# A change to a kernel

A Trainium2 kernel in Tile. Each change is traced through the code before it is run; then its result is given, and at the end why.

## The inputs

From the reference program:

~~~python
D_MODEL = 1024
BATCH = 1
SEQ = 256
DEPTH = 1
CHUNK = 64
Q_BLOCK = 128
MEM_LEN = 256
MEM_HEADS = 4
MEM_DIM = D_MODEL // MEM_HEADS
FOX_DIM = 64
FOX_W = D_MODEL // 4
FOX_HEADS = FOX_W // FOX_DIM
DIFF_QK_DIM = 32
DIFF_V_DIM = 2 * DIFF_QK_DIM
DIFF_W = D_MODEL // 4
DIFF_HEADS = DIFF_W // DIFF_V_DIM
HGRN_DIM = 128
HGRN_W = D_MODEL - FOX_W - DIFF_W
HGRN_HEADS = HGRN_W // HGRN_DIM
MIX_W = FOX_W + DIFF_W + HGRN_W
IN_SIZES = (FOX_W, FOX_W, FOX_W, FOX_HEADS, DIFF_W, DIFF_W, DIFF_W, HGRN_W, HGRN_W, HGRN_W, HGRN_W)
IN_W = sum(IN_SIZES)
N_EXPERTS = 16
N_GROUPS = 4
EXPERTS_PER_GROUP = N_EXPERTS // N_GROUPS
TOP_K = 2
EXPERT_FF = D_MODEL // 2
ALPHA = (2 * DEPTH) ** 0.25
BETA = (8 * DEPTH) ** -0.25
LN_EPS = 1e-5
kernel_name = 'hybrid_fox_diff_hgrn2_moe_encoder'
_drawn_inputs = setup_inputs
def setup_inputs(seed: int = 0) -> dict:
    key = jax.random.key(seed)
    ks = jax.random.split(key, 26)
    f32 = jnp.float32
    def nrm(k, shape, scale):
        return jax.random.normal(k, shape, f32) * scale
    d = D_MODEL
    return {
        'x': nrm(ks[0], (BATCH, SEQ, d), 1.0),
        'mem': nrm(ks[1], (BATCH, MEM_LEN, d), 1.0),
        'ln_in_g': 1.0 + nrm(ks[2], (d,), 0.02),
        'ln_in_b': nrm(ks[3], (d,), 0.02),
        'w_in': nrm(ks[4], (DEPTH, d, IN_W), d ** -0.5),
        'fox_fb': jax.random.uniform(ks[5], (DEPTH, FOX_HEADS), f32, 1.0, 3.0),
        'lam_q1': nrm(ks[6], (DEPTH, DIFF_QK_DIM), 0.1),
        'lam_k1': nrm(ks[7], (DEPTH, DIFF_QK_DIM), 0.1),
        'lam_q2': nrm(ks[8], (DEPTH, DIFF_QK_DIM), 0.1),
        'lam_k2': nrm(ks[9], (DEPTH, DIFF_QK_DIM), 0.1),
        'diff_norm_g': 1.0 + nrm(ks[10], (DEPTH, DIFF_V_DIM), 0.02),
        'hgrn_lb': nrm(ks[11], (DEPTH, HGRN_W), 0.1),
        'hgrn_norm_g': 1.0 + nrm(ks[12], (DEPTH, HGRN_DIM), 0.02),
        'w_out': nrm(ks[13], (DEPTH, MIX_W, d), BETA * MIX_W ** -0.5),
        'mem_wq': nrm(ks[14], (DEPTH, d, d), d ** -0.5),
        'mem_wk': nrm(ks[15], (DEPTH, d, d), d ** -0.5),
        'mem_wv': nrm(ks[16], (DEPTH, d, d), d ** -0.5),
        'mem_wo': nrm(ks[17], (DEPTH, d, d), BETA * d ** -0.5),
        'router_w': nrm(ks[18], (d, N_EXPERTS), d ** -0.5),
        'router_b': nrm(ks[19], (N_EXPERTS,), 0.01),
        'w1': nrm(ks[20], (DEPTH, N_EXPERTS, d, EXPERT_FF), d ** -0.5),
        'w3': nrm(ks[21], (DEPTH, N_EXPERTS, d, EXPERT_FF), d ** -0.5),
        'w2': nrm(ks[22], (DEPTH, N_EXPERTS, EXPERT_FF, d), BETA * EXPERT_FF ** -0.5),
        'ln_g': 1.0 + nrm(ks[23], (DEPTH, 3, d), 0.02),
        'ln_b': nrm(ks[24], (DEPTH, 3, d), 0.02),
    }
def setup_inputs(seed=0):
    import zlib
    import numpy as np
    out = dict(_drawn_inputs(seed))
    spreads = {}
    factors = {'lam_q1': 2.692,
     'lam_k1': 2.687,
     'lam_k2': 8.0,
     'diff_norm_g': 3.487,
     'hgrn_norm_g': 3.507}
    for name, (base, spread) in spreads.items():
        noise = np.random.default_rng([zlib.crc32(name.encode()), seed]).standard_normal(out[name].shape)
        drawn = base * np.exp(spread * noise) if base else spread * noise
        out[name] = jnp.asarray(drawn.astype(out[name].dtype))
    for name, factor in factors.items():
        out[name] = (out[name] * factor).astype(out[name].dtype)
    return out
~~~

## The kernel

This version passes the check below. Parts that the changes do not touch are left out, as marked.

~~~python
import math
from contextlib import ExitStack
import concourse.bass as bass
import concourse.tile as tile
from concourse import mybir
from concourse.masks import make_identity
from concourse._compat import with_exitstack
F32 = mybir.dt.float32
F32R = mybir.dt.float32r
BF = mybir.dt.bfloat16
I32 = mybir.dt.int32
AF = mybir.ActivationFunctionType
OP = mybir.AluOpType
AX = mybir.AxisListType
PSUM = bass.MemoryType.PSUM
P = 128
T = 256
D = 1024
KT = 8
NE = 16
FF = 512
CAP = 64
ALPHA = 2.0 ** 0.25
IALPHA = 1.0 / ALPHA
EPS = 1e-5
LAM_INIT = 0.2
NEG = -1e30
# ... lines 28 to 34 stand in the diff
    ctx: ExitStack,
    tc: tile.TileContext,
    x, mem, ln_in_g, ln_in_b, w_in, fox_fb, lam_q1, lam_k1, lam_q2, lam_k2,
    diff_norm_g, hgrn_norm_g, w_out, mem_wq, mem_wk, mem_wv, mem_wo,
    router_w, router_b, w1, w3, w2, ln_g, ln_b,
    out,
    dbg=None,
):
    nc = tc.nc
    V, S, G, TE = nc.vector, nc.scalar, nc.gpsimd, nc.tensor
    def tap(name, ap):
        if dbg is not None and name in dbg:
# ... lines 47 to 53 left out
    const = ctx.enter_context(tc.tile_pool(name="const", bufs=1))
    small = ctx.enter_context(tc.tile_pool(name="small", bufs=3))
    keep = ctx.enter_context(tc.tile_pool(name="keep", bufs=1))
    ringa = ctx.enter_context(tc.tile_pool(name="ringa", bufs=1))
    ps_ctx = ExitStack()
    pp_ = ps_ctx.enter_context(tc.tile_pool(name="pp", bufs=1, space=PSUM))
    pools = [None]
    ws = ctx.enter_context(tc.tile_pool(name="ws", bufs=1))
    xa = ctx.enter_context(tc.tile_pool(name="xa", bufs=1))
    mix_ctx = ExitStack()
    mix = mix_ctx.enter_context(tc.tile_pool(name="mix", bufs=1, side="right"))
    NA, NB_ = 3, 8
    cnt = [0]
    class Ring:
        def __init__(self, slots):
            self.slots, self.pos = slots, 0
        def next(self, n=SLOT):
            pool, tag, bufs = self.slots[self.pos % len(self.slots)]
            self.pos += 1
            cnt[0] += 1
            return pool.tile([P, n], F32, tag=tag, name=f"w_{cnt[0]}", bufs=bufs)
    class Slots:
# ... lines 76 to 79 left out
        def get(self, name):
# ... lines 81 to 83 left out
            cnt[0] += 1
            t = self.pool.tile(self.shape, self.dt, tag=tag, name=f"{name}_{cnt[0]}", bufs=1)
# ... lines 86 to 93 left out
        def put(self, t):
            self.free.append(self.held.pop(id(t))[0])
    b1 = Slots(pp_, "b1", 2, [P, 512])
    b2 = Slots(pp_, "b2", 2, [P, 1024])
    bj = Slots(pp_, "bj", 2, [P, 512])
    x4 = Slots(mix, "x4", 2, [P, 1024])
    ring = Ring([(ringa, f"wa{i}", 1) for i in range(NA)])
    def t8(tag, dt=F32):
        cnt[0] += 1
        return xa.tile([P, KT, T], dt, tag=f"t8{tag}", name=f"t8{tag}_{cnt[0]}", bufs=1)
    def sm(shape, name, dt=F32, bufs=3):
        cnt[0] += 1
        return small.tile(shape, dt, tag=f"sm_{'_'.join(map(str, shape))}_{dt}", name=f"{name}_{cnt[0]}", bufs=bufs)
# ... lines 107 to 115 stand in the diff
        nc.sync.dma_start(mt[:, tb, :], mem[tb * P:(tb + 1) * P, :])
    rows0 = []
    for i, a in enumerate((ln_in_g, ln_in_b)):
        rows0.append(x4.get(f"row{i}"))
        S.dma_start(rows0[i][0:1, :], a.unsqueeze(0))
    def load_w(src, c0, n, parts=1):
        t = ring.next()
        tv = t[:, :KT * n].rearrange("p (k n) -> p k n", k=KT)
        sv = src[:, c0:c0 + n].rearrange("(k p) n -> p k n", p=P)
        for i in range(parts):
            k = slice(i * KT // parts, (i + 1) * KT // parts)
            nc.sync.dma_start(tv[:, k, :], sv[:, k, :])
        return t, n
    S.preload_act_table_set("natural_log_exp_and_others")
    ident = const.tile([P, P], F32, tag="ident", name="ident")
    make_identity(nc, ident)
    epsc = const.tile([P, 2], F32, tag="epsc", name="epsc")
    G.memset(epsc[:, 0:1], EPS)
    G.memset(epsc[:, 1:2], EPS * IALPHA * IALPHA)
    gb0 = ws.tile([P, 2, D], F32, tag="act", name="gb0", bufs=1)
    for i in range(2):
        G.partition_broadcast(gb0[:, i, :], rows0[i][0:1, :])
        x4.put(rows0[i])
    def load_gb(ln, t):
        gb = t.rearrange("p (a d) -> p a d", a=2)
        for i, a in enumerate((ln_g, ln_b)):
            nc.sync.dma_start(gb[:, i, :], a[0, ln:ln + 1, :].to_broadcast([P, D]))
        return gb
    def rsqrt(dst, v, eps_ap, eps, n, beside=None):
        l = sm([P, n], "rs_l")
        S.activation(l, v, AF.Ln, bias=eps_ap)
        S.activation(dst, l, AF.Exp, scale=-0.5)
# ... lines 148 to 150 left out
        V.scalar_tensor_tensor(a, v, eps, dst, op0=OP.add, op1=OP.mult)
        V.tensor_mul(a, a, dst)
        V.tensor_scalar(a, a, -0.5, 1.5, op0=OP.mult, op1=OP.add)
        V.tensor_mul(dst, dst, a)
    def ln_rows(dst, z, st, gb, eps_i, eps, then=None):
        mv = sm([P, 2], "mv")
        V.bn_aggr(mv, st)
        r = sm([P, 1], "rstd")
        def first(half):
            c = slice(512 * half, 512 * half + 512)
            zc = z[half] if isinstance(z, list) else z[:, c]
            V.scalar_tensor_tensor(dst[:, c], zc, mv[:, 0:1], gb[:, 0, c], op0=OP.subtract, op1=OP.mult)
        rsqrt(r, mv[:, 1:2], epsc[:, eps_i:eps_i + 1], eps, 1, lambda: first(0))
        for half in range(2):
            c = slice(512 * half, 512 * half + 512)
            if half:
                first(1)
            V.scalar_tensor_tensor(dst[:, c], dst[:, c], r, gb[:, 1, c], op0=OP.mult, op1=OP.add)
# ... lines 169 to 171 left out
    def do_split(full, a):
        hi, lo = a
        S.copy(hi, full)
        V.tensor_sub(lo, full, hi.bitcast(F32))
    def to_T(src, tb, a=None, full=None, ps=b1):
        c0, c1 = tb * P, (tb + 1) * P
        pss = []
        for half in range(2):
            o = ps1("tr") if pools[0] else (yield from ps.need("tr"))
            for k in range(4):
                kt = 4 * half + k
                TE.transpose(o[:, k * P:(k + 1) * P], src[:, kt * P:(kt + 1) * P], ident)
            pss.append(o)
        yield
        for half, o in enumerate(pss):
# ... lines 187 to 190 left out
            elif half == 0:
                S.copy(full[:, k0:k1, c0:c1], i)
            else:
                V.tensor_copy(full[:, k0:k1, c0:c1], i)
            if not pools[0]:
                ps.put(o)
    def split_w(j, half):
        t, n = j.w
        if half == 0:
            cnt[0] += 1
            i = n_split[0] // 2 % 2
            j.ws = tuple(ws.tile([P, SLOT], F32R, tag=f"{tag}{i}", name=f"{tag}_{cnt[0]}", bufs=1) for tag in ("wh", "wl"))
        sl = slice(half * 4 * n, (half + 1) * 4 * n)
        S.copy(j.ws[0][:, sl], t[:, sl])
        on(f"wl.{j.key}.{half}", V).tensor_sub(j.ws[1][:, sl], t[:, sl], j.ws[0][:, sl].bitcast(F32))
    def parts(j):
        return tuple(a[:, :KT * j.n].rearrange("p (k n) -> p k n", k=KT) for a in j.ws)
    def proj_a(o, w, cb, a):
        wh, wl = w
        ah, al = a
        c = slice(cb * P, (cb + 1) * P)
        for kt in range(KT):
            TE.matmul(o, wh[:, kt, c], ah[:, kt, :], start=(kt == 0), stop=False)
            TE.matmul(o, wh[:, kt, c], al[:, kt, :], start=False, stop=False)
        for kt in range(KT):
            TE.matmul(o, wl[:, kt, c], ah[:, kt, :], start=False, stop=(kt == KT - 1))
    def proj_b(o, w, tb, a, part=range(KT), first=True, last=True):
        wh, wl = w
        ah, al = a
        c = slice(tb * P, (tb + 1) * P)
        for n, kt in enumerate(part):
            TE.matmul(o, ah[:, kt, c], wh[:, kt, :], start=(first and n == 0), stop=False)
            TE.matmul(o, al[:, kt, c], wh[:, kt, :], start=False, stop=False)
        for n, kt in enumerate(part):
            TE.matmul(o, ah[:, kt, c], wl[:, kt, :], start=False, stop=(last and n == len(part) - 1))
    PLACE = {}
    for eng, names in ((V, VECTOR), (S, SCALAR), (G, POOL)):
# ... lines 228 to 230 left out
    def copy(name, usual, dst, src):
        eng = on(name, usual)
        (eng.copy if eng is S else eng.tensor_copy)(dst, src)
# ... lines 234 to 236 left out
    class Halves:
        def __init__(self, lo, hi):
            self.t = lo, hi
        def __getitem__(self, i):
# ... lines 241 to 243 left out
            return self.t[k.start // 4][p, slice(k.start % 4, k.stop - k.start // 4 * 4), c]
    def act(dt=F32R):
        cnt[0] += 1
        return ws.tile([P, KT, T], dt, tag="act", name=f"act_{cnt[0]}", bufs=1)
    def act4(dt=F32R):
        cnt[0] += 1
        return ws.tile([P, 4, T], dt, tag="act4", name=f"act4_{cnt[0]}", bufs=2)
# ... lines 251 to 253 left out
        def __init__(self, name, src, c0, n, half, after=None):
# ... lines 255 to 270 left out
    def tick():
        todo = list(active)
        while todo:
            blocked, moved = [], False
            for g in todo:
                n = len(active)
                try:
                    if next(g) == WAIT:
                        blocked.append(g)
# ... lines 280 to 287 left out
    def run_half(half, beside=tick, first=False):
# ... lines 289 to 297 left out
        if half:
            j.after(j)
            done.add(j.name)
            n_run[0] += 1
    def run(n=1, extra=None, first=False):
        for _ in range(n):
# ... lines 304 to 313 left out
    def finish(g):
        for _ in g:
            pass
    def until(*names):
        while not all(n in done for n in names):
# ... lines 319 to 321 left out
    def job_a(name, src, c0, a, evac):
# ... lines 323 to 329 left out
        jobs.append(Job(name, src, c0, 256, half, after))
    def job_b(name, src, c0, a, evac):
# ... lines 332 to 338 left out
        jobs.append(Job(name, src, c0, 256, half, after))
    def to(name, eng, dst):
        return lambda ps: copy(name, eng, dst, ps)
# ... lines 342 to 344 left out
    memT = t8("D", F32R), t8("E", F32R)
# ... lines 346 to 351 left out
    dq = mix.tile([P, 2, T], F32, tag="dq", name="dq")
    dk = mix.tile([P, 2, T], F32, tag="dk", name="dk")
    dv = mix.tile([P, 2, 256], F32, tag="dv", name="dv")
    lf = mix.tile([P, 2, 4], F32, tag="lf", name="lf")
    h = keep.tile([P, 2, D], F32, tag="h", name="h")
# ... lines 357 to 363 left out
    def hf_chain(i, ps):
# ... lines 365 to 370 left out
        S.activation(e, e, AF.Exp, scale=-1.0)
        S.activation(e, e, AF.Ln, bias=1.0)
        yield
        V.scalar_tensor_tensor(l, psv, 0.0, e, op0=OP.min, op1=OP.subtract)
        V.scalar_tensor_tensor(e, psv, -1.0, l, op0=OP.mult, op1=OP.add)
# ... lines 376 to 378 left out
        V.tensor_tensor_scan(c.rearrange("p a t -> p (a t)"), ones_seg.rearrange("p a b -> p (a b)"),
                             l.rearrange("p a t -> p (a t)"), 0.0, op0=OP.mult, op1=OP.add)
        G.tensor_sub(hck[:, 2 * i:2 * i + 2, :], c, e)
        x4.put(t)
        done.add(f"hc{i}")
    def job_hf(i):
# ... lines 385 to 392 left out
        jobs.append(Job(f"hf{i}", w_in, 2052 + 256 * i, 256, half, after))
    def job_fv():
# ... lines 395 to 398 left out
        def after(j):
            for tb, ps in enumerate(j.pss):
                V.tensor_add(lf[:, tb, :], ps[:, 256:260], fb)
                copy("fv", V, fv[:, tb, :], ps[:, :256])
                bj.put(ps)
            fe = sm([P, 2, 4], "fe", bufs=1)
            S.activation(fe, lf, AF.Abs)
            S.activation(fe, fe, AF.Exp, scale=-1.0)
            S.activation(fe, fe, AF.Ln, bias=1.0)
            V.scalar_tensor_tensor(lf, lf, 0.0, fe, op0=OP.min, op1=OP.subtract)
        jobs.append(Job("fv", w_in, 512, 260, half, after))
    def job_hi(i):
        job_b(f"hi{i}", w_in, 2564 + 256 * i, hT,
              lambda ps: copy(f"hi{i}", V, hv()[:, :, 256 * i:256 * i + 256], ps))
# ... lines 413 to 422 left out
        S.activation(e, e, AF.Exp, scale=-1.0)
        S.activation(e, e, AF.Ln, bias=1.0)
        yield
        V.scalar_tensor_tensor(e, psv, 0.0, e, op0=OP.min, op1=OP.subtract)
# ... lines 427 to 446 left out
    sts = {}
    def res_mm(ln, j, i, tb, a):
        proj_b(j.ps[:, :256], parts(j), tb, a)
    def res_out(ln, j, i, tb, ps=None):
        c = slice(256 * i, 256 * i + 256)
        if (ln, tb) not in sts:
            sts[ln, tb] = const.tile([P, 4, 6], F32, tag=f"st{tb}", name=f"st{ln}{tb}")
# ... lines 454 to 467 left out
    yTs, h1T, at = [], [], []
# ... lines 469 to 502 left out
    for _ in range(WARM0):
# ... lines 504 to 510 left out
    def ln_in_chain(tb):
        st = sm([P, 2, 6], "st", bufs=2)
        for c in range(2):
            V.bn_stats(st[:, c, :], xz[:, tb, c * 512:(c + 1) * 512])
# ... lines 515 to 527 left out
    G.memset(rowU, 1.0)
    G.affine_select(out=rowU[:, 0, :], in_=rowU[:, 0, :], compare_op=OP.is_ge, fill=0.0,
                    base=0, pattern=[[1, P]], channel_multiplier=-1)
    rowG = mix.tile([P, 2, P], F32, tag="rowG", name="rowG")
    G.memset(rowG, 8.0)
    G.affine_select(out=rowG[:, 1, :], in_=rowG[:, 1, :], compare_op=OP.is_gt, fill=0.0,
                    base=0, pattern=[[-1, P]], channel_multiplier=1)
    foxm = mix.tile([P, 2, 2, P], BF, tag="foxm", name="foxm")
    G.memset(foxm, 0.0)
    for i in range(2):
        G.affine_select(out=foxm[:, i, 1, :], in_=foxm[:, i, 1, :], compare_op=OP.is_ge,
                        fill=NEG, base=0, pattern=[[-1, P]], channel_multiplier=1)
    dfm = mix.tile([P, 3, P], BF, tag="dfm", name="dfm")
    G.memset(dfm, 0.0)
    for i in (0, 2):
        G.memset(dfm[0:64, i, 64:128], NEG)
    LEVELS = [128, 64, 32, 16, 8, 4, 2]
    lmask = {}
    for B in LEVELS[2:]:
        hb = B // 2
        m = mix.tile([P, P // B, hb], BF, tag=f"lm{B}", name=f"lm{B}")
        G.memset(m, 1.0)
        G.affine_select(out=m, in_=m, compare_op=OP.is_ge, fill=0.0, base=0,
                        pattern=[[-B, P // B], [0, hb]], channel_multiplier=1)
        G.affine_select(out=m, in_=m, compare_op=OP.is_ge, fill=0.0, base=hb - 1,
# ... lines 553 to 555 left out
    G.memset(ones_seg, 1.0)
    G.memset(ones_seg[:, :, 0:1], 0.0)
    strict = const.tile([P, 2, P], BF, tag="strict", name="strict")
    G.memset(strict, 1.0)
    G.affine_select(out=strict[:, 0, :], in_=strict[:, 0, :], compare_op=OP.is_gt, fill=0.0,
                    base=0, pattern=[[1, P]], channel_multiplier=-1)
    iota1 = const.tile([P, CAP], F32, tag="iota1", name="iota1")
    G.iota(iota1, pattern=[[1, CAP]], base=1, channel_multiplier=0,
           allow_small_or_imprecise_dtypes=True)
    grp16 = const.tile([P, NE], F32, tag="grp16", name="grp16")
    G.iota(grp16, pattern=[[1, 4], [0, 4]], base=0, channel_multiplier=0,
           allow_small_or_imprecise_dtypes=True)
    iota16 = const.tile([P, NE], F32, tag="iota16", name="iota16")
    G.iota(iota16, pattern=[[1, NE]], base=0, channel_multiplier=0,
           allow_small_or_imprecise_dtypes=True)
    blk1 = mix.tile([P, P], F32, tag="blk1", name="blk1")
    G.memset(blk1, 0.0)
    for i in range(2):
        G.memset(blk1[64 * i:64 * i + 64, 64 * i:64 * i + 64], 1.0 / 64)
# ... lines 575 to 578 left out
    G.memset(hA[:, :1024], 0.0)
    def apply_level(sp, B):
# ... lines 581 to 583 left out
        if B >= 64:
            for b in range(P // B):
                r = slice(b * B, b * B + hB)
                copy(f"A{B}", V, o[r, :, b, :], i[r, :, b, :])
# ... lines 588 to 590 left out
    def level_chain(B):
# ... lines 592 to 595 left out
        if B <= 64:
            mid = cv[:, :, hB - 1:hB]
            on(f"K{B}", G).tensor_sub(xv[:, :, :hB], bc(mid, hB), kv[:, :, :hB])
            on(f"Q{B}", G).tensor_sub(xv[:, :, hB:], cv[:, :, hB:], bc(mid, hB))
            yield
            S.activation(X, X, AF.Exp)
        elif B == 128:
            G.tensor_sub(xv[:, :, :64], bc(cv[:, :, 63:64], 64), kv[:, :, :64])
# ... lines 604 to 606 left out
        else:
            s01 = sm([P, 4, 1], "s01", bufs=1)
            V.tensor_add(s01, cv[:, :, 63:64], cv[:, :, 127:128])
            G.tensor_sub(xv[:, :, :64], bc(s01, 64), kv[:, :, :64])
            G.tensor_sub(xv[:, :, 64:128], bc(cv[:, :, 127:128], 64), kv[:, :, 64:128])
            G.tensor_add(xv[:, :, 192:256], cv[:, :, 192:256], bc(cv[:, :, 191:192], 64))
# ... lines 613 to 624 left out
        else:
            for n in range(8):
                c = slice(n * P, (n + 1) * P)
# ... lines 628 to 631 left out
        if B == 256:
            copy("A01", S, A01, sp.rearrange("p (n t) -> p n t", n=4))
# ... lines 634 to 638 left out
    def diag_chain():
        sp = yield from b2.need("Sd")
        kf, qf = (a.rearrange("p a t -> p (a t)") for a in (hk(), hq()))
        for n in range(8):
            c = slice(n * P, (n + 1) * P)
# ... lines 644 to 649 left out
    def hgrn_chain():
# ... lines 651 to 661 left out
        for tb in range(2):
            for n in range(4):
                c = slice(n * P, (n + 1) * P)
# ... lines 665 to 673 left out
        S.activation(sq, po, AF.Square, scale=math.sqrt(1.0 / 128))
# ... lines 675 to 685 left out
        for n in range(8):
            TE.transpose(pt[:, n * P:(n + 1) * P], sq[:, n * P:(n + 1) * P], ident)
# ... lines 688 to 690 left out
        for tb in range(2):
            o = pt[:, tb * 512:tb * 512 + 512].rearrange("p (n t) -> p n t", n=4)
            hi, lo = (a[:, 4:8, tb * P:(tb + 1) * P] for a in yTs)
            S.activation(hi, o, AF.Copy, scale=vc[:, 0:1])
            V.scalar_tensor_tensor(lo, o, vc[:, 0:1], hi.bitcast(F32), op0=OP.mult, op1=OP.subtract)
            yield
        b2.put(pt)
    def y_ready():
        yield from until("hq0", "hq1", "hg0", "hg1", "hf0", "hf1", "hi0", "hi1", "dq", "dk", "dv", "fq", "fk", "fv")
        if not yTs:
            yTs.extend((t8("B", F32R), t8("C", F32R)))
    def softmax_rows(ps_view, dst_view, nh, scale, name):
        mx = sm([P, nh], name + "mx")
        V.reduce_max(mx, ps_view, axis=AX.X)
        nm = sm([P, nh], name + "nm")
        V.tensor_scalar_mul(nm, mx, -scale)
        se = sm([P, nh], name + "se")
        for i in range(nh):
            S.activation(dst_view[:, i], ps_view[:, i], AF.Exp, scale=scale,
                         bias=nm[:, i:i + 1], accum_out=se[:, i:i + 1])
        return se
    def fox_chain():
        yield from until("fv", "fq", "fk")
        L = mix.tile([P, 4, 3, P], F32, tag="w6", name="L", bufs=1)
        for hd in range(4):
            G.tensor_scalar(L[:, hd, 0:2, :], rowU, lf[:, 0, hd:hd + 1], None, op0=OP.mult)
            G.tensor_scalar(L[:, hd, 2, :], rowU[:, 0, :], lf[:, 1, hd:hd + 1], None, op0=OP.mult)
        yield
        yield
        fP = mix.tile([P, 1536], F32, tag="fP", name="fP", bufs=1)
        pvs = []
        for tb in range(2):
            psl = yield from b2.need("fl")
            ns = P * (tb + 1)
            tq = slice(tb * P, (tb + 1) * P)
            banks = [psl[:, par * 512:par * 512 + 2 * ns] for par in range(2)]
            for par in range(2):
                bv = banks[par]
                mrhs = foxm[:, :, 1, :] if tb == 0 else foxm.rearrange("p a b t -> p (a b t)")
                TE.matmul(bv if tb else bv.rearrange("p (a t) -> p a t", a=2), identb, mrhs,
                          start=True, stop=False)
            for pr in range(2):
                for par in range(2):
                    rows = slice(64 * par, 64 * par + 64)
                    TE.matmul(banks[par][:, pr * ns:(pr + 1) * ns], fq[rows, pr, tq], fk[rows, pr, :ns],
                              start=False, stop=False)
            for pr in range(2):
                for par in range(2):
                    hd = 2 * pr + par
                    o = banks[par][:, pr * ns:(pr + 1) * ns]
                    last = pr == 1
                    if tb == 0:
                        TE.matmul(o, L[:, hd, 0, :], rowG[:, 1, :], start=False, stop=last)
                    else:
                        TE.matmul(o[:, :P], L[:, hd, 1, :], rowG[:, 1, :], start=False, stop=False)
                        TE.matmul(o, L[:, hd, 2, :], rowG.rearrange("p a t -> p (a t)"),
                                  start=False, stop=last)
# ... lines 748 to 750 left out
            psv = psl.rearrange("p (a c) -> p a c", a=2)[:, :, :2 * ns].rearrange(
# ... lines 752 to 757 left out
            for hh in range(4):
                S.activation(pv[:, hh, :], psv[:, hh // 2, hh % 2, :], AF.Exp, scale=0.125,
                             bias=nm[:, hh:hh + 1], accum_out=se[:, hh:hh + 1])
            b2.put(psl)
            pvs.append((pv, se, ns))
# ... lines 763 to 768 left out
        PT = mix.tile([P, 1536], F32, tag="w6", name="PT", bufs=1)
        PT0 = PT[:, :1024].rearrange("p (h t) -> p h t", h=4)
        PT1 = PT[:, 1024:1536].rearrange("p (h t) -> p h t", h=4)
        for tb, sb in ((0, 0), (1, 0), (1, 1)):
            pt = yield from b1.need("fpt")
            for hh in range(4):
                TE.transpose(pt[:, hh * P:(hh + 1) * P], pvs[tb][0][:, hh, sb * P:(sb + 1) * P], ident)
            yield
            ptv = pt.rearrange("p (h t) -> p h t", h=4)
            copy(f"PT{tb}{sb}", V if sb else S, PT1 if sb else PT0[:, :, tb * P:(tb + 1) * P], ptv)
# ... lines 779 to 781 left out
        for pr in range(2):
            py = yield from b1.need("fy")
            for par in range(2):
                hd, hh = 2 * pr + par, 2 * par + pr
# ... lines 786 to 790 left out
            do_split(py[:, :T], [a[:, pr:pr + 1, :].rearrange("p a t -> p (a t)") for a in yTs])
# ... lines 792 to 794 left out
    def diff_prep():
# ... lines 796 to 800 left out
        V.reduce_sum(ls, lamv[:, 0:2, :], axis=AX.X)
        S.activation(ls, ls, AF.Exp)
        lam = mix.tile([P, 1], F32, tag="lam", name="lam")
        V.scalar_tensor_tensor(lam, ls[:, 0:1], LAM_INIT, ls[:, 1:2], op0=OP.add, op1=OP.subtract)
        dst["lam"], dst["g"] = lam, dg8
    de = Slots(mix, "de", 2, [P, 2, 384])
    dT_ = Slots(mix, "dT", 2, [P, 384])
    dy_ = Slots(mix, "dy", 2, [P, 1024])
    def diff_chain(hd):
        j, hj = hd // 2, hd % 2
        e = yield from de.need("e")
        psl = yield from b2.need("dl")
# ... lines 813 to 826 stand in the diff
        mx = sm([P, 2, 2], "dmx")
        for tb in range(2):
            V.reduce_max(mx[:, :, tb], psv[:, :, cs[tb]], axis=AX.X)
        V.tensor_scalar_mul(mx, mx, -DSC)
        se = sm([P, 2, 2], "dse")
        for tb in range(2):
            for m in range(2):
                S.activation(e[:, m, cs[tb]], psv[:, m, cs[tb]], AF.Exp, scale=DSC,
                             bias=mx[:, m, tb:tb + 1], accum_out=se[:, m, tb:tb + 1])
        b2.put(psl)
        yield
        V.reciprocal(se, se)
        V.tensor_scalar(se[:, 1, :], se[:, 1, :], dst["lam"], None, op0=OP.mult)
        for tb in range(2):
            V.tensor_scalar(e[:, 1, cs[tb]], e[:, 1, cs[tb]], se[:, 1, tb:tb + 1], None, op0=OP.mult)
        for tb in range(2):
            V.scalar_tensor_tensor(e[:, 0, cs[tb]], e[:, 0, cs[tb]], se[:, 0, tb:tb + 1], e[:, 1, cs[tb]],
                                   op0=OP.mult, op1=OP.subtract)
        yield
        pt = yield from b1.need("dpt")
        for q, c0 in enumerate((0, 128, 256)):
            TE.transpose(pt[:, q * P:(q + 1) * P], e[:, 0, c0:c0 + P], ident)
# ... lines 849 to 851 left out
        copy(f"dT{hd}", S, dT, pt[:, :384])
# ... lines 853 to 856 left out
        rows = slice(64 * hj, 64 * hj + 64)
        o = dyp[rows, :T]
# ... lines 859 to 863 left out
        if hj == 0:
# ... lines 865 to 867 left out
        copy(f"dy{hd}", S, dst[j][rows, :T], o)
        b1.put(dyp)
        if hj == 0:
# ... lines 871 to 881 left out
        S.activation(rs, rs, AF.Exp, scale=-0.5)
# ... lines 883 to 885 left out
        V.tensor_scalar(s2, s2, -0.5, 1.5, op0=OP.mult, op1=OP.add)
        V.tensor_mul(rs, rs, s2)
        V.scalar_tensor_tensor(y, y, dst["g"], rs, op0=OP.mult, op1=OP.mult)
# ... lines 889 to 892 left out
    def diffs():
        yield from until("dq", "dk")
# ... lines 895 to 904 left out
    rb_pool = ctx.enter_context(tc.tile_pool(name="ringb", bufs=1, side="right"))
    ering = Ring([(rb_pool, f"wb{i}", 1) for i in range(NB_ - 1)])
    gb1 = load_gb(0, rb_pool.tile([P, 2048], F32, tag=f"wb{NB_ - 1}", name="gb1", bufs=1))
    PIECES = {(NE - 1, 4): 2, (NE - 1, 5): 4}
    def load_chunk(e, i, r=None):
        tv = (r or ering).next(2048).rearrange("p (k n) -> p k n", k=4)
# ... lines 911 to 920 left out
    for pr in range(NE // 2):
        echunks += [(2 * pr + ee, i) for ee in range(2) for i in range(4)]
        echunks += [(2 * pr + ee, 4 + i) for i in range(2) for ee in range(2)]
    n_chunk = [0]
    experts = [[[None] * 6 for _ in range(2)] for _ in range(NE // 2)]
    def expert_chunks(n):
        for _ in range(min(n, len(echunks) - n_chunk[0])):
# ... lines 928 to 930 left out
    def expert_ahead(pr):
        expert_chunks(12 * (pr + 1) - n_chunk[0])
# ... lines 933 to 939 left out
    def ln1_chain(tb):
        yield from ln_rows(h[:, tb, :], xz[:, tb, :], sts[0, tb], gb1, 1, EPSA)
# ... lines 942 to 949 left out
    def mem_chain(hd):
        psl = yield from b2.need("ml")
        qT = hold["qT"]
        for tb in range(2):
            for kk in range(2):
                TE.matmul(psl[:, tb * 256:(tb + 1) * 256], qT[:, 2 * hd + kk, tb * P:(tb + 1) * P],
# ... lines 956 to 958 left out
        se = softmax_rows(psl[:, :512].rearrange("p (b s) -> p b s", b=2), pv, 2, 1.0 / 16, "m")
        b2.put(psl)
# ... lines 961 to 965 left out
        for sb in range(2):
            for tb in range(2):
                TE.transpose(pt[:, sb * T + tb * P:sb * T + (tb + 1) * P], pv[:, tb, sb * P:(sb + 1) * P], ident)
        yield
        copy(f"pT{hd}", S if hd % 2 else V, pT, pt.rearrange("p (s t) -> p s t", s=2))
# ... lines 971 to 975 left out
        for dd in range(2):
            d = 2 * hd + dd
            for sb in range(2):
                TE.matmul(pa[:, dd * T:(dd + 1) * T], hold["mv"][:, sb, d * P:(d + 1) * P],
# ... lines 980 to 986 left out
    ering.slots += [(rb_pool, f"wb{NB_ - 1}", 1)] + [(xa, f"t8{t}", 1) for t in "DE"]
    mem = [mem_chain(hd) for hd in range(4)]
    def go(*heads):
# ... lines 990 to 995 left out
    for hd in range(3):
        run_half(0, nothing)
        go(hd, hd)
        run_half(1, nothing)
        if hd:
            go(hd - 1)
        go(hd, hd)
# ... lines 1003 to 1010 left out
    def part(n, hd):
        for tb in range(2):
            proj_b(js[n].ps[:, tb * 256:(tb + 1) * 256], parts(js[n]), tb, at, range(2 * hd, 2 * hd + 2),
                   hd == 0 and tb == 0, hd == 3 and tb == 1)
    go(0, 3, 1, 3)
    part(0, 0)
    go(2, 2)
    part(0, 1)
    go(3, 3)
    splits_ahead(2 * i + 4)
    part(0, 2)
    go(3, 3)
    part(1, 0)
    part(1, 1)
    part(0, 3)
    finish(mem[2])
    finish(mem[3])
    ering.slots += [(xa, f"t8{t}", 1) for t in "FB"]
    expert_chunks(NB_ + 4 - n_chunk[0])
    splits_ahead(2 * i + 6)
    for tb in range(2):
        res_out(1, js[0], 0, tb, js[0].ps[:, tb * 256:(tb + 1) * 256])
    part(1, 2)
    part(1, 3)
    splits_ahead(2 * i + 8)
    for tb in range(2):
# ... lines 1037 to 1049 left out
    pgT = const.tile([P, 2, P], F32R, tag="pgT", name="pgT")
    poh = const.tile([P, 2, 2 * P], F32R, tag="poh", name="poh")
    gs8 = const.tile([P, 2, 8], F32, tag="gs8", name="gs8")
    V.memset(gs8, NEG)
    pp = pp_.tile([P, 1024], F32, tag="b20", name="pos", bufs=1)
    lgs = [pp_.tile([P, 1024], F32, tag="b21", name="lg", bufs=1)]
    def logits(tb, kts):
        lg = lgs[tb][:, :NE]
        for kt in kts:
            TE.matmul(lg, h2T[:, kt, tb * P:(tb + 1) * P], rw[:, kt, :], start=(kt == 0), stop=(kt == KT - 1))
    def route(tb):
        z = sm([P, NE], "z")
        S.activation(z, lgs[tb][:, :NE], AF.Exp, scale=-1.0)
# ... lines 1063 to 1068 left out
        biased = sm([P, 4, 4], "biased", bufs=2)
# ... lines 1070 to 1072 left out
        s6 = sm([P, 4, 6], "s6", bufs=2)
# ... lines 1074 to 1092 left out
        V.tensor_scalar(pen, grp16, f8[:, 0:1], NEG, op0=OP.not_equal, op1=OP.mult)
# ... lines 1094 to 1098 left out
        V.tensor_scalar(se, iota16, f8[:, 0:1], None, op0=OP.is_equal)
        yield
        V.scalar_tensor_tensor(se, iota16, f8[:, 1:2], se, op0=OP.is_equal, op1=OP.add)
# ... lines 1102 to 1107 left out
        yield
        V.scalar_tensor_tensor(pos[:, tb, :], o, 1.0, selb[:, tb, :], op0=OP.add, op1=OP.mult)
        yield
    def gates(tb):
        oh = sm([P, NE], "oh")
        V.tensor_mul(oh, selb[:, tb, :], scores[:, tb, :])
        gsum = sm([P, 1], "gsum")
        V.reduce_sum(gsum, oh, axis=AX.X)
        V.reciprocal(gsum, gsum)
        V.tensor_scalar(gate[:, tb, :], oh, gsum, IALPHA, op0=OP.mult, op1=OP.mult)
    h2p = [None, None]
    def one_hot(q, tb):
# ... lines 1120 to 1131 stand in the diff
            kt = 4 * half + k
            TE.transpose(ps[:, k * P:(k + 1) * P], h[:, tb, kt * P:(kt + 1) * P], ident)
        S.copy(h2T[:, 4 * half:4 * half + 4, tb * P:(tb + 1) * P], ps.rearrange("p (k t) -> p k t", k=4))
        b1.put(ps)
    def warm(n):
        for _ in range(n):
            TE.matmul(wm[:, :P], ident, ident, start=True, stop=True)
    def z_mm(n, tb):
        j = js[n]
        j.ps = (bj if tb else b1).get("z")
        res_mm(1, j, 2 + n, tb, at)
    def z_out(n, tb):
# ... lines 1144 to 1150 left out
    l = ln_rows(h[:, 0, :], xz[:, 0, :], sts[1, 0], gb2, 1, EPSA)
# ... lines 1152 to 1155 left out
    ering.slots += ring.slots + [(ws, f"wl{i}", 1) for i in range(2)]
    expert_chunks(NA + 2)
    ering.slots += [(xa, "t8A", 1), (xa, "t8C", 1)]
    tr_half(0, 0)
    tr_half(0, 1)
    logits(0, range(KT))
    z_out(1, 1)
    wm = bj.get("wm")
    lgs.append(bj.get("lg"))
    warm(WARM[0])
    r0, r1 = route(0), route(1)
    l = ln_rows(h[:, 1, :], xz[:, 1, :], sts[1, 1], gb2, 1, EPSA)
    next(l)
    next(r0)
    h2p[0] = ws.tile([P, 2, D], F32R, tag="act", name="h2hi", bufs=1)
# ... lines 1171 to 1177 left out
    logits(1, range(4, KT))
    warm(WARM[4])
    S.copy(h2p[0][:, 0, :], h[:, 0, :])
    h2p[1] = keep.tile([P, 2, D], F32R, tag="xz", name="h2lo")
    G.tensor_sub(h2p[1][:, 0, :], h[:, 0, :], h2p[0][:, 0, :].bitcast(F32))
    for _ in range(LEAD):
        next(r0)
    next(r1)
    S.copy(h2p[0][:, 1, :], h[:, 1, :])
    G.tensor_sub(h2p[1][:, 1, :], h[:, 1, :], h2p[0][:, 1, :].bitcast(F32))
    for _ in r0:
        next(r1)
    bj.put(wm)
# ... lines 1191 to 1210 stand in the diff
    cmax = sm([P, 1], "cmax")
    V.reduce_max(cmax, pc, axis=AX.X)
    cmaxi = const.tile([P, 1], I32, tag="cmaxi", name="cmaxi")
    V.tensor_copy(cmaxi, cmax)
    preload(SILU)
    expert_chunks(2)
    man_ctx.close()
    ps_ctx.close()
# ... lines 1219 to 1231 stand in the diff
        for tb in range(2):
            TE.transpose(gt[:, tb * P:(tb + 1) * P], p[:, tb], ident)
        for tb in range(2):
            TE.matmul(gt[:, 2 * P:2 * P + 2], p[:, tb], gate[:, tb, 2 * pr:2 * pr + 2], start=(tb == 0), stop=(tb == 1))
        V.tensor_copy(pgT, gt[:, :2 * P].rearrange("p (b t) -> p b t", b=2))
        for ee in range(2):
            r = slice(64 * ee, 64 * ee + 64)
            V.tensor_copy(gsl[r, pr:pr + 1], gt[r, 2 * P + ee:2 * P + ee + 1])
    def stage1(pr, ee, we, beside=()):
        hp = []
        beside = list(beside)
        for wi in range(2):
            hps = ps1(f"h{wi}")
            for kt in range(KT):
                for half in range(2):
                    TE.matmul(hps[64 * half:64 * half + 64, :256], xg4[:, kt, (2 * (pr % 2) + ee) * CAP:(2 * (pr % 2) + ee + 1) * CAP],
                              we[2 * wi + kt // 4][:, kt % 4, half * 256:half * 256 + 256],
                              start=(kt == 0), stop=(kt == KT - 1))
                if kt % 4 == 3 and beside:
                    beside.pop(0)()
            hp.append(hps)
        hid = pk[:, ee]
        S.activation(hid, hp[0][:, :256], AF.Silu)
        V.tensor_mul(hid, hid, hp[1][:, :256])
    def hid_T(ee):
        hid = pk[:, ee]
        hps = ps1("hidT")
        for c in range(2):
            TE.transpose(hps[:, c * P:(c + 1) * P], hid[:, c * P:(c + 1) * P], ident)
        hidT = pk[:, 2 + ee].rearrange("p (c f s) -> p c f s", c=2, f=2)
        S.copy(hidT, hps[:, :2 * P].rearrange("p (c f s) -> p c f s", c=2, f=2))
        return hidT
    def stage2(half, hidTs, wss, yp, kts=range(4)):
        for kt in kts:
            for ee in range(2):
                TE.matmul(yp[64 * ee:64 * ee + 64, :], hidTs[ee][:, kt % 2, kt // 2, :],
                          wss[ee][4 + half][:, kt, :], start=(kt == 0), stop=(kt == 3))
    def split_y(pr, yp):
# ... lines 1270 to 1286 stand in the diff
        hx = hx.rearrange("p (k t) -> p k t", k=KT)
        hid2 = hid2.rearrange("p (a b c) -> p a b c", a=2, b=2)
        wr = Ring(slots[2:])
        for tb in range(2):
            finish(to_T(h2p[0][:, tb, :].bitcast(F32), tb, full=hx))
            for half in range(2):
                ps = ps1("otr")
                for k in range(4):
                    kt = 4 * half + k
                    TE.transpose(ps[:, k * P:(k + 1) * P], h2p[1][:, tb, kt * P:(kt + 1) * P].bitcast(F32), ident)
                o = hx[:, 4 * half:4 * half + 4, tb * P:(tb + 1) * P]
                V.tensor_add(o, o, ps.rearrange("p (k t) -> p k t", k=4))
        go = scores
        V.tensor_scalar(go, pos, float(CAP), None, op0=OP.is_gt)
        V.tensor_mul(go, go, gate)
        for e in range(NE):
            for wi in range(2):
                we = [load_chunk(e, 2 * wi + i, wr) for i in range(2)]
                for tb in range(2):
                    hps = ps1(f"oh{wi}")
                    for kt in range(KT):
                        TE.matmul(hps, hx[:, kt, tb * P:(tb + 1) * P], we[kt // 4][:, kt % 4, :],
                                  start=(kt == 0), stop=(kt == KT - 1))
# ... lines 1310 to 1316 stand in the diff
                    TE.transpose(tp[:, c * P:(c + 1) * P], hid2[:, 0, tb, c * P:(c + 1) * P], ident)
                V.tensor_copy(hid2[:, 1, tb], tp)
# ... lines 1319 to 1335 stand in the diff
            combine(1)
        hidTs.append(hid_T(1))
        by_slots(pr)
        if pr % 2:
            for tb in range(2):
                one_hot(pr // 2 + 1, tb)
        yp = ps1("y")
        stage2(0, hidTs, wss, yp)
        split_y(pr, yp)
        if pr % 2:
            gather()
        yield
        yp = ps1("y")
# ... lines 1349 to 1382 stand in the diff
    with tc.manual_schedule():
        for pr in range(LAST):
            expert_ahead(pr + 1)
            p = pair(pr)
            if pr == LAST - 1:
                next(p)
            else:
                finish(p)
        n = len(ering.slots)
        rest = [ering.slots[(ering.pos + i) % n] for i in range(n - 14)]
        gb3, rows = (rest[i][0].tile([P, 2048], F32, tag=rest[i][1], name=f"gb3{i}", bufs=rest[i][2])
                     for i in range(2))
        gb3 = gb3.rearrange("p (a d) -> p a d", a=2)
        for i, a in enumerate((ln_g, ln_b)):
            nc.sync.dma_start(rows[0:1, i * D:(i + 1) * D], a[0, 2:3, :])
            G.partition_broadcast(gb3[:, i, :], rows[0:1, i * D:(i + 1) * D])
    with tc.If(rv > CAP):
        overflow(rest[1:])
    with tc.manual_schedule():
        finish(p)
        sts = last_pair()
        preload(LOGEXP)
        mv = sm([P, 2, 2], "mv")
# ... lines 1406 to 1434 stand in the diff
_OUTS = [((1, 256, 1024), 'float32')]
def kernel(**inputs):
    import numpy as _np
    import concourse.bacc as _bacc
    import concourse.tile as _tile
    from concourse import mybir as _mybir
    from concourse.bass_utils import run_bass_kernel_spmd as _run
    nc = _bacc.Bacc("TRN2", target_bir_lowering=False, num_devices=1)
    arrays, args = {}, []
    for name in _INS:
        a = _np.ascontiguousarray(inputs[name])
        arrays[f"in_{name}_dram"] = a
        args.append(nc.dram_tensor(f"in_{name}_dram", a.shape, _mybir.dt.from_np(a.dtype), kind="ExternalInput").ap())
    for i, (shape, dtype) in enumerate(_OUTS):
        dt = _mybir.dt.from_np(_np.dtype(dtype))
        args.append(nc.dram_tensor(f"out_{i}_dram", shape, dt, kind="ExternalOutput").ap())
# ... lines 1451 to 1455 left out
~~~

## The check

Each version is built for the chip and then run in the instruction-level simulator with its race detector on. The run must end, and the outputs must be finite and agree with the reference within bounds. A version can fail by a data race, a semaphore race, a deadlock, NaN or inf, wrong values, a read of memory that it has not written, or a refusal by the build. The simulator fills memory that was never written with NaN and refuses most reads of bytes that still belong to an earlier tile. Tile gives a tile its slot at its first write; tiles of one tag take their slots in the order in which the code first writes them, while other ready work may be reordered; a deadlock over slots is found when the kernel is built.

## Change 1, to the kernel above

~~~diff
--- before.py
+++ after.py
@@ -28,7 +28,7 @@
 SLOT = 8 * 260
 VECTOR = ""
 SCALAR = ""
-WARM0 = 8
+WARM0 = 5
 POOL = "wl.mo2.1 wl.mo3.1"
 @with_exitstack
 def encoder_kernel(
@@ -107,9 +107,6 @@
     def ps1(name):
         cnt[0] += 1
         return pools[0].tile([P, 512], F32, tag="p1", name=f"{name}_{cnt[0]}", bufs=4)
-    def psq(name, i):
-        cnt[0] += 1
-        return pools[0].tile([P, 512], F32, tag=f"q{i}", name=f"{name}_{cnt[0]}", bufs=1)
     xz = keep.tile([P, 2, D], F32, tag="xz", name="xz")
     mt = t8("A").rearrange("p k t -> p (k t)").rearrange("p (b c) -> p b c", b=2)
     for tb in range(2):
@@ -813,14 +810,13 @@
         for m in range(2):
             TE.matmul(psl[:, m * 512:m * 512 + 384], identb, dfm.rearrange("p a t -> p (a t)"),
                       start=True, stop=False)
-        for m in range(2):
-            i = 2 * hj + m
-            rows = slice(32 * i, 32 * i + 32)
-            bv = psl[:, m * 512:m * 512 + 384]
-            TE.matmul(bv[:, 0:128], dq[rows, j, 0:128], dk[rows, j, 0:128],
-                      start=False, stop=False, tile_position=(32 * i, 0))
-            TE.matmul(bv[:, 128:384], dq[rows, j, 128:256], dk[rows, j, :],
-                      start=False, stop=True, tile_position=(32 * i, 0))
+        for tb in range(2):
+            for m in range(2):
+                i = 2 * hj + m
+                rows = slice(32 * i, 32 * i + 32)
+                bv = psl[:, m * 512 + 128 * tb:m * 512 + 128 + 256 * tb]
+                TE.matmul(bv, dq[rows, j, tb * P:(tb + 1) * P], dk[rows, j, :P * (tb + 1)],
+                          start=False, stop=(tb == 1), tile_position=(32 * i, 0))
         yield
         psv = psl.rearrange("p (m c) -> p m c", m=2)
         cs = (slice(0, 128), slice(128, 384))
@@ -1120,12 +1116,13 @@
         V.tensor_tensor(poh[:, tb].rearrange("p (e c) -> p e c", e=4),
                         iota1.unsqueeze(1).to_broadcast([P, 4, CAP]),
                         bc(pos[:, tb, 4 * q:4 * q + 4].unsqueeze(2), CAP), op=OP.is_equal)
-    def gather_mm(tb, xgs):
-        for kt in range(KT):
-            for i in range(2):
-                TE.matmul(xgs[kt // 2][:, kt % 2 * 256:(kt % 2 + 1) * 256], h2p[i][:, tb, kt * P:(kt + 1) * P],
-                          poh[:, tb], start=(tb == 0 and kt % 2 == 0 and i == 0),
-                          stop=(tb == 1 and kt % 2 == 1 and i == 1))
+    def gather_mm(i, xg, tbs=range(2)):
+        for tb in tbs:
+            for k in range(2):
+                for part in range(2):
+                    TE.matmul(xg[:, k * 256:(k + 1) * 256], h2p[part][:, tb, (2 * i + k) * P:(2 * i + k + 1) * P],
+                              poh[:, tb], start=(tb == 0 and k == 0 and part == 0),
+                              stop=(tb == 1 and k == 1 and part == 1))
     def tr_half(tb, half):
         ps = b1.get("tr")
         for k in range(4):
@@ -1191,20 +1188,22 @@
     bj.put(lgs[1])
     xgs0 = [b1.get("xg"), b1.get("xg"), bj.get("xg"), bj.get("xg")]
     one_hot(0, 0)
-    gather_mm(0, xgs0)
+    for i in range(4):
+        gather_mm(i, xgs0[i], [0])
     finish(r1)
     one_hot(0, 1)
-    gather_mm(1, xgs0)
+    for i in range(4):
+        gather_mm(i, xgs0[i], [1])
     for tb in range(2):
         gates(tb)
     tap("h2", h)
     tap("scores", scores)
     tap("gate", gate)
     xg4 = ws.tile([P, KT, 2 * P], F32, tag="wh0", name="xg4", bufs=1)
-    def gather_out(xgs):
-        for i in range(4):
-            (S.copy, V.tensor_copy)[i % 2](xg4[:, 2 * i:2 * i + 2, :], xgs[i].rearrange("p (k t) -> p k t", k=2))
-    gather_out(xgs0)
+    def gather_out(i, xg):
+        (S.copy, V.tensor_copy)[i % 2](xg4[:, 2 * i:2 * i + 2, :], xg.rearrange("p (k t) -> p k t", k=2))
+    for i in range(4):
+        gather_out(i, xgs0[i])
     pc = pp[:, 2 * NE:3 * NE]
     TE.matmul(pc, strict[:, 1, :], selb[:, 0, :], start=True, stop=False)
     TE.matmul(pc, strict[:, 1, :], selb[:, 1, :], start=False, stop=True)
@@ -1219,13 +1218,21 @@
     pools[0] = ctx.enter_context(tc.tile_pool(name="p8", bufs=1, space=PSUM, reuse_waits="tile"))
     yhl = ws.tile([P, 2, 512], F32R, tag="act4", name="yhl", bufs=2)
     pk = ws.tile([P, 4, 256], F32, tag="act4", name="pk", bufs=2)
-    ering.slots.append((ws, "wh1", 1))
+    ering.slots += [(ws, "wh1", 1), (keep, "h", 1)]
+    acc = [[pools[0].tile([P, 512], F32, tag=f"acc{tb}{half}", name=f"acc{tb}{half}") for half in range(2)] for tb in range(2)]
+    def begin_acc():
+        idr = yhl[:, 0, :P]
+        S.copy(idr, ident)
+        for tb in range(2):
+            for half in range(2):
+                for i in range(2):
+                    TE.matmul(acc[tb][half], idr, h2p[i][:, tb, half * 512:half * 512 + 512], start=(i == 0), stop=False)
     gsl = const.tile([P, NE // 2], F32, tag="gsl", name="gsl")
     def gather():
-        xgs = [psq("xg", i) for i in range(4)]
-        for tb in range(2):
-            gather_mm(tb, xgs)
-        gather_out(xgs)
+        for i in range(4):
+            xg = ps1("xg")
+            gather_mm(i, xg)
+            gather_out(i, xg)
     def by_slots(pr):
         gt = ps1("gt")
         p = poh[:, :, pr % 2 * P:(pr % 2 + 1) * P].bitcast(F32)
@@ -1270,17 +1277,10 @@
         S.activation(yhl[:, 0], yp, AF.Copy, scale=gsl[:, pr:pr + 1])
         V.scalar_tensor_tensor(yhl[:, 1], yp, gsl[:, pr:pr + 1], yhl[:, 0].bitcast(F32),
                                op0=OP.mult, op1=OP.subtract)
-    def combine(half):
-        c = slice(half * 512, half * 512 + 512)
-        for tb in range(2):
-            o = psq("cp", 2 * half + tb)
-            for i in range(2):
-                TE.matmul(o, pgT[:, tb, :], yhl[:, i], start=(i == 0), stop=(i == 1))
-            V.tensor_add(h[:, tb, c], o, h[:, tb, c])
-    def combine_last():
+    def combine(half, last=False):
         for i in range(2):
             for tb in range(2):
-                TE.matmul(cps[tb][1], pgT[:, tb, :], yhl[:, i], start=False, stop=(i == 1))
+                TE.matmul(acc[tb][half], pgT[:, tb, :], yhl[:, i], start=False, stop=(last and i == 1))
     def overflow(slots):
         hx, hid2 = (slots[i][0].tile([P, 2048], F32, tag=slots[i][1], name=f"ov{i}", bufs=slots[i][2])
                     for i in range(2))
@@ -1310,7 +1310,8 @@
                     if wi == 0:
                         S.activation(hid2[:, 0, tb], hps, AF.Silu)
                     else:
-                        V.tensor_mul(hid2[:, 0, tb], hid2[:, 0, tb], hps)
+                        V.scalar_tensor_tensor(hid2[:, 0, tb], hps, go[:, tb, e:e + 1], hid2[:, 0, tb],
+                                               op0=OP.mult, op1=OP.mult)
             for tb in range(2):
                 tp = ps1("ohT")
                 for c in range(4):
@@ -1319,17 +1320,15 @@
             we = [load_chunk(e, 4 + i, wr) for i in range(2)]
             for tb in range(2):
                 for half in range(2):
-                    c = slice(half * 512, half * 512 + 512)
-                    yp = ps1("oy")
                     for kt in range(4):
-                        TE.matmul(yp, hid2[:, 1, tb, kt * P:(kt + 1) * P], we[half][:, kt, :],
-                                  start=(kt == 0), stop=(kt == 3))
-                    V.scalar_tensor_tensor(h[:, tb, c], yp, go[:, tb, e:e + 1], h[:, tb, c],
-                                           op0=OP.mult, op1=OP.add)
+                        TE.matmul(acc[tb][half], hid2[:, 1, tb, kt * P:(kt + 1) * P], we[half][:, kt, :],
+                                  start=False, stop=False)
     LAST = NE // 2 - 1
     def pair(pr):
         wss = experts[pr]
         stage1(pr, 0, wss[0])
+        if pr == 0:
+            begin_acc()
         stage1(pr, 1, wss[1])
         hidTs = [hid_T(0)]
         if pr:
@@ -1349,34 +1348,26 @@
         stage2(1, hidTs, wss, yp)
         combine(0)
         split_y(pr, yp)
-    cps = [[None, None], [None, None]]
     def last_pair():
         wss = experts[LAST]
-        def to_psum(tb, half):
-            def f():
-                cps[tb][half] = psq("cp", 2 * half + tb)
-                TE.matmul(cps[tb][half], ident, h[:, tb, half * 512:half * 512 + 512], start=True, stop=False)
-            return f
         stage1(LAST, 0, wss[0], (lambda: combine(1),))
         hidTs = [hid_T(0)]
-        stage1(LAST, 1, wss[1], (to_psum(0, 1), to_psum(1, 1)))
+        stage1(LAST, 1, wss[1])
         by_slots(LAST)
         hidTs.append(hid_T(1))
         sts = [sm([P, 2, 6], "st", bufs=2) for _ in range(2)]
         def stats(half):
             for tb in range(2):
-                V.bn_stats(sts[tb][:, half, :], cps[tb][half])
+                V.bn_stats(sts[tb][:, half, :], acc[tb][half])
         y0, y1 = ps1("y"), ps1("y")
         stage2(0, hidTs, wss, y0)
         split_y(LAST, y0)
         stage2(1, hidTs, wss, y1, range(1))
-        combine(0)
-        for tb in range(2):
-            cps[tb][0] = h[:, tb, :512]
+        combine(0, True)
         stats(0)
         stage2(1, hidTs, wss, y1, range(1, 4))
         split_y(LAST, y1)
-        combine_last()
+        combine(1, True)
         stats(1)
         return sts
     rv = nc.values_load(cmaxi[0:1, 0:1], min_val=0, max_val=T)
@@ -1406,29 +1397,31 @@
         for tb in range(2):
             V.bn_aggr(mv[:, tb, :], sts[tb])
         r = sm([P, 2], "rstd")
+        pool, tag, bufs = rest[2]
+        o = pool.tile([P, 2, D], F32, tag=tag, name="o", bufs=bufs)
         def blk(tb, half):
             c = slice(512 * half, 512 * half + 512)
-            return h[:, tb, c], cps[tb][half], gb3[:, 0, c], gb3[:, 1, c], out[tb * P:(tb + 1) * P, c]
+            return o[:, tb, c], acc[tb][half], gb3[:, 0, c], gb3[:, 1, c], out[tb * P:(tb + 1) * P, c]
         def first(tb, half):
-            o, z, g, b, _ = blk(tb, half)
-            V.scalar_tensor_tensor(o, z, mv[:, tb, 0:1], g, op0=OP.subtract, op1=OP.mult)
+            d, z, g, b, _ = blk(tb, half)
+            V.scalar_tensor_tensor(d, z, mv[:, tb, 0:1], g, op0=OP.subtract, op1=OP.mult)
         def second(tb, half):
-            o, z, g, b, d = blk(tb, half)
-            V.scalar_tensor_tensor(o, o, r[:, tb:tb + 1], b, op0=OP.mult, op1=OP.add)
-            nc.sync.dma_start(d, o)
+            d, z, g, b, dr = blk(tb, half)
+            V.scalar_tensor_tensor(d, d, r[:, tb:tb + 1], b, op0=OP.mult, op1=OP.add)
+            nc.sync.dma_start(dr, d)
         rsqrt(r, mv[:, :, 1], epsc[:, 1:2], EPSA, 2, lambda: first(0, 0))
         nmr = sm([P, 1], "nmr")
         V.scalar_tensor_tensor(nmr, mv[:, 1, 0:1], -1.0, r[:, 1:2], op0=OP.mult, op1=OP.mult)
-        o, z, g, b, d = blk(1, 1)
-        S.activation(o, z, AF.Identity, scale=r[:, 1:2], bias=nmr)
-        G.tensor_mul(o, o, g)
-        G.tensor_add(o, o, b)
+        d, z, g, b, dr = blk(1, 1)
+        S.activation(d, z, AF.Identity, scale=r[:, 1:2], bias=nmr)
+        G.tensor_mul(d, d, g)
+        G.tensor_add(d, d, b)
         second(0, 0)
         first(0, 1)
         second(0, 1)
         first(1, 0)
         second(1, 0)
-        nc.sync.dma_start(d, o)
+        nc.sync.dma_start(dr, d)
 _INS = ['x', 'mem', 'ln_in_g', 'ln_in_b', 'w_in', 'fox_fb', 'lam_q1', 'lam_k1', 'lam_q2', 'lam_k2',
         'diff_norm_g', 'hgrn_norm_g', 'w_out', 'mem_wq', 'mem_wk', 'mem_wv', 'mem_wo',
         'router_w', 'router_b', 'w1', 'w3', 'w2', 'ln_g', 'ln_b']
~~~

### Trace

**Step 1. The diff, hunk by hunk.**
- `WARM0` goes from 8 to 5.
- `psq`, and with it the PSUM tags `q0`..`q3`, is removed.
- `diff_chain`: the four score matmuls into `psl` are reordered from m-major to tb-major.
- `gather_mm` now serves one `xg` bank per call, with a `tbs` list.
- `xgs0` is filled by eight calls, and `gather_out` takes one bank.
- After `p8` opens, `ering.slots` gains `wh1` and `(keep, "h", 1)`. Four `acc` tiles appear. `begin_acc` uses `yhl[:, 0, :P]`. `gather` uses `ps1`.
- `combine` accumulates into `acc`, and `combine_last` goes.
- `overflow` scales the hidden rows by `go` and accumulates into `acc`.
- `pair(0)` calls `begin_acc`. `last_pair` loses `to_psum` and `cps`.
- The tail writes to a new tile `o` in the slot `rest[2]`, and local names change.

**Step 2. Diff scores.** The slice is `m * 512 + 128 * tb : m * 512 + 128 + 256 * tb`. For tb=0, m=0 it gives 0:128. For tb=1, m=0 it gives 128:384. For m=1 it gives 512:640 and 640:896. The moving widths are `P * (tb + 1)` = 128 and 256, so the shapes agree. The mask matmul has `start=True` over 0:384 of each bank, so every column's bit is set and later matmuls add.

Do different row tiles now meet in one bank? The issue order is (rows 32i, bank 0), (rows 32(i+1), bank 1), then the same two again. Bank m is only ever fed by row tile 2hj+m after the full-height mask. The Trainium skill's PSUM page names two row tiles in one bank × quadrant as the collision. Here each bank gets only one such row tile, so the case does not arise.

**Step 3. Gather flags.** Per bank the new order is tb, k, part. The start comes only at tb=0, k=0, part=0 and clears the whole 2 KiB bank's bits. At k=1, part=0 the bits of columns 256:512 are clear, so that matmul overwrites; part=1 adds; tb=1 adds everywhere. The stop is at tb=1, k=1, part=1. With `[0]` and then `[1]`, the second call has no start, as the sum needs. The kt index is `2 * i + k`, matching `xg4[:, 2 * i:2 * i + 2, :]`.

**Step 4. PSUM budget.** `p8` holds `p1` × 4 banks and acc00, acc01, acc10, acc11, one 2 KiB bank each: 8 of 8. The old total was 4 + 4. `ps_ctx.close()` frees the earlier pool first.

**Step 5. Can the `p1` ring stall in `gather`?** The order in an odd pair is y, xg0, xg1, xg2, xg3, y. With four slots, xg3 may take the first y's slot, whose readers are `split_y` on ScalarE and VectorE, coded earlier. The second y may take xg0's slot, read by `S.copy` into `xg4`, also coded earlier. Those copies wait on both stage1 calls having read `xg4`, which precede them on TensorE. All dependencies point backward in code order, so there is no cycle.

**Step 6. Seeding acc.** `S.copy(idr, ident)` writes an F32R tile, and both operands of the seed matmul are F32R. For each bank, i=0 has start and i=1 adds, giving hi + lo = h. `h2p` is taken from `h[:, 0, :]` and `h[:, 1, :]` after ln_rows. The old chain of `V.tensor_add` into `h` began at the same value.

Who uses `yhl` next? `split_y(0, yp)` comes later in code, so the write waits for the seed matmuls. The first `combine` is `combine(0)` of pair 0, after `begin_acc`. No other matmul with start touches these banks, so their bits stay set until the end.

**Step 7. Number of combines.** In pairs 0..6, half 0 is combined inside its own pair, and half 1 in the next pair's `if pr:` branch or in stage1(LAST, 0). `combine(0, True)` and `combine(1, True)` close pair 7. Each half therefore gets eight additions. `pgT` is rewritten by `by_slots(pr)` only after the previous pair's `combine(1)`, in pair 7 too.

**Step 8. Slot `h` in the ring.** `h` is [P, 2, D] F32 = 8192 bytes, and `next(2048)` is also 8192. Is `h` read after being handed out? The old readers in `combine`, `to_psum`, `overflow` and `blk` are all changed. What remains is the copies and subs into `h2p` and the transposes, all earlier. Tile waits on those before the DMA.

Printed appends give 7, 10, 12, 17, 19 and now 21 slots. Printed chunk counts are 12, then 5, then 2: 19, so pos 19 and 20 fall on `wh1` and `h`, then 0. Whether `gb2` also takes a ring slot is in left-out lines.

**Step 9. `rest`.** n = 21 gives 7 free entries. The 14 live chunks are twelve of pair 7 and two `(e, 5)` chunks of pair 6, the last 14 positions. `rest[0]` is gb3. `rest[1]` is rows and then hx. `rest[2]` is hid2. `rest[3:]` gives `wr` four slots, two in use per projection. `o` takes `rest[2]` after the If, when hid2's accesses lie behind it. Every ring slot holds at least 8192 bytes, which is `o`'s size.

**Step 10. Overflow algebra.** `hps * go * silu` scales token rows before the transpose. The second matrix product is linear, so it equals the old scaling afterwards. The operands are one PSUM tensor, one SBUF tensor and a [P, 1] scalar, legal on VectorE. The matmuls have no start and add to set bits. The groups stay open across the If with no read between. The Trainium skill does not say anything of runtime branches here, but the bits belong to physical PSUM and persist.

**Step 11. Tail.** `stats(0)` reads acc[.][0] after the stop in `combine(0, True)`. TensorE then writes only `p1` banks and acc[.][1]. `S.activation(d, z)` reads acc[1][1] while VectorE reads acc[0][0], [0][1] and [1][0], which are other banks. `first` has one PSUM input. In `blk`, `o` is the new tile, and no later line rebinds it. All four blocks are written before `second` or the last DMA reads them. `dr` is bound before its use.

**Step 12. `WARM0`.** It only sets a loop count. The body is left out, and a positive count keeps any write that it makes.

**Step 13. Weighing.** No step leaves a fault. The riskiest new access is the chunk DMA into `h`'s slot, closed by `h2p` and `acc` replacing each later read of `h`. Next is the long accumulation in `acc`, closed by `start=(i == 0)` in `begin_acc` and no other start on those banks. The residual doubt is ring position and builder treatment of open groups over the If. The forecast is that the version passes.

Verdict before the run: it passes the check (chance of passing: 86 in 100).

### Result

The version passed the check.

## Why change 1 passed

A near version deadlocked:

~~~text
DeadlockException: Deadlock detected!
Tile w_332_3259 (needed by I-3260, InstDMACopy from kernel.py::914) is waiting for a slot of tag 'h' of pool 'keep' (bufs=1); all of that tag's slots are held by h_115.
If the tiles on a line above must be live at the same time, raise bufs= for their tag or give some of them another tag.
  line 1442, in kernel: with _tile.TileContext(nc) as tc:
~~~

From that version to this one:

~~~diff
--- before.py
+++ after.py
@@ -1398,21 +1398,23 @@
             V.bn_aggr(mv[:, tb, :], sts[tb])
         r = sm([P, 2], "rstd")
+        pool, tag, bufs = rest[2]
+        o = pool.tile([P, 2, D], F32, tag=tag, name="o", bufs=bufs)
         def blk(tb, half):
             c = slice(512 * half, 512 * half + 512)
-            return h[:, tb, c], acc[tb][half], gb3[:, 0, c], gb3[:, 1, c], out[tb * P:(tb + 1) * P, c]
+            return o[:, tb, c], acc[tb][half], gb3[:, 0, c], gb3[:, 1, c], out[tb * P:(tb + 1) * P, c]
         def first(tb, half):
-            o, z, g, b, _ = blk(tb, half)
-            V.scalar_tensor_tensor(o, z, mv[:, tb, 0:1], g, op0=OP.subtract, op1=OP.mult)
+            d, z, g, b, _ = blk(tb, half)
+            V.scalar_tensor_tensor(d, z, mv[:, tb, 0:1], g, op0=OP.subtract, op1=OP.mult)
         def second(tb, half):
-            o, z, g, b, d = blk(tb, half)
-            V.scalar_tensor_tensor(o, o, r[:, tb:tb + 1], b, op0=OP.mult, op1=OP.add)
-            nc.sync.dma_start(d, o)
+            d, z, g, b, dr = blk(tb, half)
+            V.scalar_tensor_tensor(d, d, r[:, tb:tb + 1], b, op0=OP.mult, op1=OP.add)
+            nc.sync.dma_start(dr, d)
         rsqrt(r, mv[:, :, 1], epsc[:, 1:2], EPSA, 2, lambda: first(0, 0))
         nmr = sm([P, 1], "nmr")
         V.scalar_tensor_tensor(nmr, mv[:, 1, 0:1], -1.0, r[:, 1:2], op0=OP.mult, op1=OP.mult)
-        o, z, g, b, d = blk(1, 1)
-        S.activation(o, z, AF.Identity, scale=r[:, 1:2], bias=nmr)
-        G.tensor_mul(o, o, g)
-        G.tensor_add(o, o, b)
+        d, z, g, b, dr = blk(1, 1)
+        S.activation(d, z, AF.Identity, scale=r[:, 1:2], bias=nmr)
+        G.tensor_mul(d, d, g)
+        G.tensor_add(d, d, b)
         second(0, 0)
         first(0, 1)
@@ -1420,5 +1422,5 @@
         first(1, 0)
         second(1, 0)
-        nc.sync.dma_start(d, o)
+        nc.sync.dma_start(dr, d)
 _INS = ['x', 'mem', 'ln_in_g', 'ln_in_b', 'w_in', 'fox_fb', 'lam_q1', 'lam_k1', 'lam_q2', 'lam_k2',
         'diff_norm_g', 'hgrn_norm_g', 'w_out', 'mem_wq', 'mem_wk', 'mem_wv', 'mem_wo',
~~~

The riskiest point is `ering.slots += [(ws, "wh1", 1), (keep, "h", 1)]`, which gives the one slot that `h` occupies to a weight chunk. That works only if no access to `h` later in the code depends on work that needs the chunks placed in that slot.

The passing version meets this. `combine` and `overflow` add into `acc`, `stats` reads `acc`, and the tail's `blk` returns `o[:, tb, c]`, with `o` taken from `rest[2]`.

In the near version `blk` still returned `h[:, tb, c]`, so `first`, `second`, the ScalarE activation and the output DMAs used `h` in the tail. Its message says that `w_332_3259`, needed by the InstDMACopy I-3260, waits for tag 'h' of pool 'keep' (bufs=1), held by `h_115`. The printed code closes the cycle: `h` is freed only after the tail, and the tail reads `acc`, which depends on expert work that needs the chunks placed in that slot.

The message states the slot rule; the code supplies the late accesses. Recounted from the printed lines, 96 % 21 = 12, so `rest` is positions 12 to 18. It contains neither `h` (20) nor `wh1` (19), and `rest[2]` is position 14, a `ringa` slot.

No program came of the near version, so nothing reached a chip.

The trace in hindsight. Step 8 decided it: it asked "Is `h` read after being handed out?" and found the old users changed, `blk` among them; step 11 confirmed that `o` is the new tile. 

Step 8's list is incomplete. `stats` also read `h` through the old `cps[tb][0]`, and `tap("h2", h)` reads it too, though before the slot is offered. Step 13 names `h2p` and `acc` as the closure and omits `o`, the line that the near version lacked.

The ring counts in steps 8 and 9 rest partly on left-out lines, as does step 12 on the loop body. The pass settles, for the build and the simulator, the doubt about groups left open over the If. Whether the overflow branch ran is not shown.

To carry over. When a change gives a long-lived tile's only slot to a ring, list every later read and write of that tile, the output tail included, and check that each now uses another tile.
